# A change to a kernel

A Trainium2 kernel in raw Bass. Each change is traced through the code before it is run; then its result is given, and at the end why.

## The inputs

From the reference program:

~~~python
D_MODEL = 1024
BATCH = 1
SEQ = 512
DEPTH = 2
DEC_BATCH = 8
DEC_SEQ = 8
PAST_LEN = 2048
PAGE_SIZE = 128
N_META = 16
MLA_HEADS = 8
MLA_Q_RANK = 256
MLA_KV_RANK = 128
MLA_NOPE = 64
MLA_ROPE = 32
MLA_V = 64
MLA_SCALE = (MLA_NOPE + MLA_ROPE) ** -0.5
ROPE_THETA = 10000.0
Q_BLOCK = 128
GLA_HEADS = 4
GLA_DK = 32
GLA_DV = 64
GLA_GATE_RANK = 16
GLA_TAU = 16.0
ML_HEADS = 4
ML_DH = 64
ML_WIDTH = ML_HEADS * ML_DH
CONV_W = 4
CHUNK = 64
MIX_WIDTH = MLA_HEADS * MLA_V + GLA_HEADS * GLA_DV + ML_WIDTH
N_EXPERTS = 16
N_GROUPS = 4
E_PER_GROUP = N_EXPERTS // N_GROUPS
TOP_K = 2
D_EXPERT = 256
ALPHA = (2 * DEPTH) ** 0.25
BETA = (8 * DEPTH) ** -0.25
LN_EPS = 1e-5
RMS_EPS = 1e-6
IN_SIZES = (MLA_Q_RANK, MLA_KV_RANK, MLA_ROPE,
            GLA_HEADS * GLA_DK, GLA_HEADS * GLA_DK, GLA_HEADS * GLA_DV, GLA_GATE_RANK, GLA_HEADS * GLA_DV,
            ML_WIDTH, ML_WIDTH, ML_HEADS, ML_HEADS, ML_WIDTH)
D_IN = sum(IN_SIZES)
~~~

The reference program's inputs, by name, type and shape:

~~~text
x_prompt: float32 [1, 512, 1024]
x_sample: float32 [8, 8, 1024]
cache_kv_latent: float32 [2, 160, 128, 128]
cache_k_rope: float32 [2, 160, 128, 32]
state_gla: float32 [2, 8, 4, 32, 64]
state_mlstm_C: float32 [2, 8, 4, 64, 64]
state_mlstm_n: float32 [2, 8, 4, 64]
state_mlstm_m: float32 [2, 8, 4]
state_mlstm_conv: float32 [2, 8, 3, 256]
page_table: int32 [8, 16]
meta_tokens: float32 [16, 1024]
ln_in_g: float32 [1024]
ln_in_b: float32 [1024]
w_in: float32 [2, 1024, 1976]
mla_q_norm: float32 [2, 256]
mla_w_uq: float32 [2, 256, 768]
mla_kv_norm: float32 [2, 128]
mla_w_ukv: float32 [2, 128, 1024]
gla_w_a: float32 [2, 16, 128]
gla_b_a: float32 [2, 128]
gla_norm: float32 [2, 64]
ml_conv_w: float32 [2, 4, 256]
ml_conv_b: float32 [2, 256]
ml_w_q: float32 [2, 4, 64, 64]
ml_w_k: float32 [2, 4, 64, 64]
ml_b_i: float32 [2, 4]
ml_b_f: float32 [2, 4]
ml_norm: float32 [2, 256]
ml_skip: float32 [2, 256]
w_out: float32 [2, 1024, 1024]
ln1_g: float32 [2, 1024]
ln1_b: float32 [2, 1024]
ln2_g: float32 [2, 1024]
ln2_b: float32 [2, 1024]
router_w: float32 [1024, 16]
router_bias: float32 [16]
moe_w_gate: float32 [2, 16, 1024, 256]
moe_w_up: float32 [2, 16, 1024, 256]
moe_w_down: float32 [2, 16, 256, 1024]
~~~

## The kernel

This version passes the check below. Parts that the changes do not touch are left out, as marked.

~~~python
from contextlib import ExitStack
import numpy as np
import concourse.bass as bass
from concourse import mybir
F32 = mybir.dt.float32
I32 = mybir.dt.int32
ALU = mybir.AluOpType
ACT = mybir.ActivationFunctionType
AX = mybir.AxisListType
P = 128
D = 1024
KD = D // P
DEPTH = 2
N_META, SEQ = 16, 512
TP = N_META + SEQ
NSEQ, TS = 8, 8
T = TP + NSEQ * TS
HALF = T // 2
# ... lines 19 to 27 left out
SCALE = float((NOPE + ROPE) ** -0.5)
# ... lines 29 to 32 left out
CONV = 4
C = 66
NCH = TP // C
# ... lines 36 to 38 left out
ALPHA = float((2 * DEPTH) ** 0.25)
LN_EPS, RMS_EPS = 1e-5, 1e-6
NEG = -1.0e30
QT = 16
NQ = TP // QT
NOVER = 2 * T // P
# ... lines 45 to 52 stand in the diff
       ("ml_skip", 2), ("ln1_g", 8), ("ln1_b", 8), ("ln2_g", 8), ("ln2_b", 8)]
VROW, _n = {}, 0
for _k, _w in VEC:
    VROW[_k] = _n
    _n += DEPTH * _w
# ... lines 58 to 60 left out
VW = dict(VEC)
def shape_constants():
# ... lines 63 to 65 left out
    def put(name, a):
        nonlocal n
        a = np.asarray(a, f).reshape(a.shape[0], -1)
        full = np.zeros((P, a.shape[1]), f)
        full[:a.shape[0]] = a
        at[name] = (n, a.shape[1])
        n += a.shape[1]
        out.append(full)
# ... lines 74 to 97 left out
    put("epsln", np.full((P, 1), LN_EPS))
    put("epsrms", np.full((P, 1), RMS_EPS))
# ... lines 100 to 102 left out
    put("rowrem", np.stack([p % ROWS_PAGE + l * POOL * ROWS_PAGE for l in range(DEPTH)], 1))
# ... lines 104 to 114 left out
def build(nc, I, O, at, ncols):
    with ExitStack() as ctx:
# ... lines 117 to 119 left out
        def S(name):
            if name not in sems:
                sems[name] = ctx.enter_context(nc.semaphore(name))
            return sems[name]
# ... lines 124 to 130 left out
        bif = sb("bif", [4, 2 * DEPTH])
        routerw = sb("routerw", [P, KD, E])
        rbias = sb("rbias", [P, E])
        xT = sb("xT", [P, KD, T])
        zT = sb("zT", [P, KD, T])
        mix = sb("mix", [P, KD, T])
        wslot = sb("wslot", [P, NSLOT, KD, P])
        lnr = sb("lnr", [P, T])
        OVN = 28900
        over = sb("over", [P, OVN])
        ps = ctx.enter_context(nc.psum_tensor("ps", [P, 8, 512], F32))
        def col(name, l, k=0):
            r = VROW[name] + (l * VW[name] if name in VW else 0) + k
            return vec[:, r:r + 1]
# ... lines 145 to 147 left out
            def get(self, *dims):
                w = int(np.prod(dims))
                v = over[:, self.n:self.n + w]
                self.n += w
                assert self.n <= OVN, self.n
                if len(dims) == 2:
                    v = v.rearrange("p (a b) -> p a b", b=dims[1])
                elif len(dims) == 3:
                    v = v.rearrange("p (a b c) -> p a b c", b=dims[1], c=dims[2])
                elif len(dims) == 4:
                    v = v.rearrange("p (a b c d) -> p a b c d", b=dims[1], c=dims[2], d=dims[3])
                return v
# ... lines 160 to 167 left out
        cq = base.get(2, T)
        ckv = base.get(T)
        small = base.get(T)
        rec = Area(base.n)
        og = rec.get(2, T)
        gq, gk = og[:, 0, :], og[:, 1, :]
        gv, gr, mv, mo = (rec.get(2, T) for _ in range(4))
        mup = rec.get(2, TP + CONV - 1)
        mus = rec.get(2, NSEQ, TS + CONV - 1)
# ... lines 177 to 179 left out
        mqm = rec.get(2, 2, T)
# ... lines 181 to 185 left out
        tmp1, tmp2, gb = nd[:, 0, 0, :], nd[:, 0, 1, :], nd[:, 1, 0, :]
# ... lines 187 to 203 left out
        ig, fg, rowF, rowm, rowwp, rowe = (mix[0:4, i, :] for i in range(6))
# ... lines 205 to 228 left out
        NPB = 5
        pq = att2.get(NPB, TP)
# ... lines 231 to 242 left out
        assert 2 * KEYS_ROW * LAT <= TP * H and 2 * KEYS_ROW * ROPE <= 2 * T
        psm = att4.get(PAST + 16)
        psT = mix[:, 0:4, :].rearrange("p a b -> p (a b)")[:, 0:17 * P]
# ... lines 246 to 269 left out
        dyn = sb("dyn", [P, NOVER + 1], I32)
        bnst = sb("bnst", [P, TT, 2, 6])
        bnag = sb("bnag", [P, TT, 2])
        rstd = sb("rstd", [P, TT])
# ... lines 274 to 279 stand in the diff
            return sum(1 for c in plan[:g + 1] if c == plan[g])
        rel_sem = {"A": S("released_by_scalar"), "D": S("released_by_vector")}
        filled = S("bank_filled")
        def full(eng, key):
            eng.wait_ge(filled, index[key] + 1)
        def bank(key):
            return ps[:, index[key] % 8, :]
        def rel(ins, key, who):
            assert plan[index[key]] == who, key
            ins.then_inc(rel_sem[who], 1)
# ... lines 290 to 297 left out
        def wseq(l, what, j):
            return l * (len(CHUNKS) + KD) + (j if what == "in" else len(CHUNKS) + j)
        block_ = ctx.enter_context(nc.Block())
        @block_.tensor
        def _(pe):
# ... lines 303 to 312 left out
            def group(key, consumer):
                g = len(plan)
                plan.append(consumer)
                index[key] = g
                if g >= 8:
                    released(g - 8)
                return ps[:, g % 8, :]
            def drained(key):
                released(index[key])
            def done(ins):
                ins.then_inc(filled, 1)
            def tr(out, in_, n):
                return nc.tensor.transpose(out, in_, ident[0:n, 0:n])
            def layer_norm(n):
                for h in range(2):
                    b = group(("mean", n, h), "D")
                    for k in range(KD):
                        i = mm(b[:, 0:HALF], ones, zT[:, k, SH[h]], start=(k == 0), stop=(k == KD - 1))
                    done(i)
                for h in range(2):
                    wait("ln_squared", 2 * n + h + 1)
                    b = group(("var", n, h), "A")
                    for k in range(KD):
                        i = mm(b[:, 0:HALF], ones, xT[:, k, SH[h]], start=(k == 0), stop=(k == KD - 1))
# ... lines 337 to 339 left out
            b = group("vec", "A")
            done(tr(b[:, 0:P], vecrows[:, :], P))
            def to_features(n):
                wait("rows_normed", n + 1)
                for k in range(KD):
                    for x in range(2):
                        b = group(("xin", n, k, x), "DA"[k % 2])
# ... lines 347 to 351 left out
            for l in range(DEPTH):
                barrier(pe, "pe")
                wait("wsmall_loaded", 16 * 5 * (l + 1))
                wait("rec_zeroed", l + 1)
                for h in range(2):
                    b = group(("small", l, h), "A")
# ... lines 358 to 377 stand in the diff
                    for j in range(2):
                        for h in range(2):
                            b = group(("mqk", l, qk, j, h), "A")
                            done(mm(b[:, 0:HALF], wqk[:, qk, j, :], uc[:, j, SH[h]], start=True, stop=True))
                wait("rows_done", l + 1)
                for n, row in enumerate((rowwp, rowe)):
                    for j in range(2):
# ... lines 385 to 392 stand in the diff
                for c in range(NCH + 1):
                    smp = c == NCH
                    n = NS if smp else C
                    cs = slice(c * C, c * C + n)
                    w = 4 * n
                    b = group(("gtok", l, c), "A")
                    for q, src in enumerate((gv[:, 0, cs], gv[:, 1, cs], kt[:, cs])):
                        i = tr(b[0:n, q * P:(q + 1) * P], src, P)
                    done(i)
                    b = group(("vtok", l, c), "A")
                    for q in range(2):
                        i = tr(b[0:n, q * P:(q + 1) * P], mv[:, q, cs], P)
# ... lines 405 to 407 left out
                    b = group(("logw", l, c), "A")
# ... lines 409 to 412 left out
                    for j in range(2):
                        i = mm(b[0:n, 2 * j * n:2 * (j + 1) * n], mk[:, j, cs], mqm[:, j, :, cs], start=True, stop=True)
                    done(i)
                    b = group(("ktok", l, c), "D")
# ... lines 417 to 422 stand in the diff
                        wait("gla_state", (NCH + 1) * l + c)
                    b = group(("go", l, c), "A")
                    for hd in range(GH):
                        r = slice(64 * (hd % 2), 64 * (hd % 2) + 64)
                        o = b[r, (hd // 2) * n:(hd // 2) * n + n]
                        mm(o, gtok[0:n, hd * GV:(hd + 1) * GV], am[0:n, hd * n:(hd + 1) * n], start=True, stop=False)
                        if smp:
                            for s in range(NSEQ):
                                i = mm(o[:, s * TS:(s + 1) * TS], sgs[:, s, :], qm[:, hd, TP + s * TS:TP + (s + 1) * TS],
# ... lines 432 to 441 left out
                            if hd < GH - 1:
                                i.then_inc(S("gla_vm_read"), 1)
                    else:
                        for hd in range(GH):
# ... lines 446 to 451 stand in the diff
                        wait("ml_state", (NCH + 1) * l + c)
                    b = group(("nd", l, c), "A")
                    for hd in range(MH):
                        r = slice(64 * (hd % 2), 64 * (hd % 2) + 64)
                        j = hd // 2
                        for x in range(2):
                            o = b[r, (2 * x + j) * n:(2 * x + j + 1) * n]
                            mm(o, vaug[0:n, hd, x * DH:(x + 1) * DH], qkw[0:n, hd * n:(hd + 1) * n], start=True, stop=False)
                            if smp:
                                for s in range(NSEQ):
                                    i = mm(o[:, s * TS:(s + 1) * TS], cns[:, j, s, x * DH:(x + 1) * DH],
                                           mqw[:, j, hd % 2, TP + s * TS:TP + (s + 1) * TS], start=False, stop=(s == NSEQ - 1))
# ... lines 464 to 466 left out
                    drained(("ktok", l, c))
# ... lines 468 to 482 left out
                    else:
                        b = group(("mu", l, c), "D")
# ... lines 485 to 488 left out
                for j in range(2):
                    for h in range(2):
                        wait("gla_sq", l + 1)
                        b = group(("gn", l, j, h), "A")
                        done(mm(b[:, 0:HALF], block, qm[:, j, SH[h]], start=True, stop=True))
                wait("ml_h", l + 1)
                for j in range(2):
                    for h in range(2):
                        b = group(("mm_", l, j, h), "D")
                        done(mm(b[:, 0:HALF], block, nd[:, 0, j, SH[h]], start=True, stop=True))
# ... lines 499 to 524 left out
                for hd in range(H):
                    r = slice(64 * (hd % 2), 64 * (hd % 2) + 64)
                    if hd == 0:
                        drained(("q", l, 5, 1))
                        drained(("wukT", l, 3))
# ... lines 530 to 539 left out
                drained(("qlat", l, H - 1, 0))
                drained(("qlat", l, H - 1, 1))
                drained(("ctok", l, 8))
                barrier(pe, "pe")
                for step in range(NQ + 3):
# ... lines 545 to 575 left out
                    if step >= 3:
# ... lines 577 to 579 left out
                        drained(("pt", l, i_, (nb - 1) // 4))
# ... lines 581 to 601 left out
                def scores_of(p_):
                    cols = [slice(TP + (2 * p_ + s) * TS, TP + (2 * p_ + s + 1) * TS) for s in range(2)]
                    for s in range(2):
                        drained(("kT", l, p_, s, 3))
                        drained(("kT", l, p_, s, 2))
                        drained(("krT", l, p_, s))
# ... lines 608 to 633 left out
                def latents_of(p_):
                    drained(("psT", l, p_, 4))
                    drained(("psT", l, p_, 3))
# ... lines 637 to 653 left out
                drained(("so", l, NSEQ // 2 - 1))
# ... lines 655 to 661 left out
                drained(("omla", l, 3, 0))
                drained(("omla", l, 3, 1))
                barrier(pe, "pe")
                for m in range(KD):
                    u = wseq(l, "out", m)
                    wait(f"wslot{u % NSLOT}", 16 * (u // NSLOT + 1))
# ... lines 668 to 673 left out
                drained(("out", l, KD - 1, 1))
# ... lines 675 to 706 left out
                def up(e):
                    wait(f"wgu{e % 2}", 32 * ((l * E + e) // 2 + 1))
                    for x in range(2):
                        drained(("xg", l, e, x))
# ... lines 711 to 720 left out
                def down(e):
                    wait(f"wdn{e % 2}", 16 * ((l * E + e) // 2 + 1))
                    drained(("hT", l, e))
# ... lines 724 to 768 left out
        def prompt_pT(eng, l, i_, op, who):
# ... lines 770 to 773 left out
            for x in range(2):
# ... lines 775 to 778 left out
                full(eng, key)
# ... lines 780 to 787 left out
                rel(i, key, who)
        @block_.scalar
        def _(act):
            f_ = nc.scalar.activation
            def sig(ins, name, k=1):
                ins.then_inc(S(name), k)
            def inverse_root(key, out, scale, eps):
                full(act, key)
                rel(f_(out, bank(key)[:, 0:HALF], ACT.Ln, bias=eps, scale=scale), key, "A")
                act.drain()
                return f_(out, out, ACT.Exp, scale=-0.5)
            def copy(key, dst, src, scale=None):
                full(act, key)
                if scale is None:
                    rel(f_(dst, src, ACT.Copy), key, "A")
                else:
                    rel(f_(dst, src, ACT.Copy, scale=scale), key, "A")
            def layer_norm(n):
                for h in range(2):
                    act.wait_ge(S("ln_centred"), 2 * n + h + 1)
                    sig(f_(xT[:, :, SH[h]], zT[:, :, SH[h]], ACT.Square), "ln_squared")
                for h in range(2):
                    sig(inverse_root(("var", n, h), lnr[:, SH[h]], 1.0 / D, cst("epsln")), "ln_root")
            copy("vec", vec[:, :], bank("vec")[:, 0:P])
            act.drain().then_inc(S("vec_ready"), 1)
            def root_of_rows(n):
                act.wait_ge(S("rows_var"), n + 1)
                f_(rstd, bnag[:, :, 1], ACT.Ln, bias=cst("epsln"))
                act.drain()
                sig(f_(rstd, rstd, ACT.Exp, scale=-0.5), "rows_root")
            def to_features(n, g, b, l):
                for k in range(1, KD, 2):
                    for x in range(2):
                        key = ("xin", n, k, x)
                        full(act, key)
                        q = slice(0, 512) if x == 0 else slice(512, T)
                        rel(f_(xT[:, k, q], bank(key)[:, 0:q.stop - q.start], ACT.Identity, bias=col(b, l, k), scale=col(g, l, k)), key, "A")
            root_of_rows(0)
            to_features(0, "ln_in_g", "ln_in_b", 0)
            for l in range(DEPTH):
                barrier(act, "act")
# ... lines 829 to 849 stand in the diff
                sig(f_(rowe, rowe, ACT.Ln, bias=cst("one", 4)), "fgate_ln")
                act.wait_ge(S("ga_abs"), l + 1)
# ... lines 852 to 865 stand in the diff
                            key = ("mqk", l, qk, j, h)
                            b = bank(key)
                            if qk:
                                copy(key, mk[:, j, SH[h]], b[:, 0:HALF], DH ** -0.5)
                            else:
                                full(act, key)
                                f_(mqm[0:64, j, 0, SH[h]], b[0:64, 0:HALF], ACT.Copy)
                                rel(f_(mqm[64:128, j, 1, SH[h]], b[64:128, 0:HALF], ACT.Copy), key, "A")
                for n, dst in enumerate((wpb, enmb)):
                    for j in range(2):
                        for h in range(2):
                            copy(("spread", l, n, j, h), dst[:, j, SH[h]], bank(("spread", l, n, j, h))[:, 0:HALF])
                act.drain().then_inc(S("spread_ready"), 1)
                for c in range(NCH + 1):
                    smp = c == NCH
                    n = NS if smp else C
                    cs = slice(c * C, c * C + n)
                    copy(("gtok", l, c), gtok[0:n, :], bank(("gtok", l, c))[0:n, 0:3 * P])
                    copy(("vtok", l, c), vaug[0:n, :, 0:DH], bank(("vtok", l, c))[0:n, 0:256].rearrange("p (h v) -> p h v", h=MH))
                    key = ("logw", l, c)
                    full(act, key)
                    if c:
                        act.wait_ge(S("kws_done"), (NCH + 1) * l + c)
# ... lines 889 to 900 stand in the diff
                        i = inverse_root(("gn", l, j, h), gv[:, j, SH[h]], 1.0 / GV, cst("epsrms"))
                i.then_inc(S("gla_root"), 1)
                act.wait_ge(S("ml_centred"), l + 1)
                f_(nd[:, 1, :, :], nd[:, 0, :, :], ACT.Square).then_inc(S("ml_hsq"), 1)
# ... lines 905 to 909 left out
                for j in range(4):
                    copy(("wukT", l, j), wukT[:, j, :], bank(("wukT", l, j))[:, 0:P])
                f_(qn[:, 0:2, :], cq, ACT.Square)
                f_(sq, ckv, ACT.Square)
# ... lines 914 to 919 left out
                for m in range(6):
                    if m == 4:
                        act.wait_ge(S("ckv_done"), l + 1)
                    for h in range(2):
                        dst = qn[:, m, SH[h]] if m < 4 else qra[:, m - 4, SH[h]]
                        copy(("q", l, m, h), dst, bank(("q", l, m, h))[:, 0:HALF])
                act.drain().then_inc(S("qra_ready"), 1)
                for hd in range(H):
                    copy(("qlat", l, hd, 1), qlat[:, SH[1], hd], bank(("qlat", l, hd, 1))[:, 0:HALF])
                for t in range(9):
                    n = P if t < 4 else QT
                    copy(("ctok", l, t), ctok[0:n, t, :], bank(("ctok", l, t))[0:n, 0:LAT + ROPE])
                act.drain().then_inc(S("ctok_ready"), 1)
                barrier(act, "act")
                for step in range(NQ + 2):
                    if step < NQ:
# ... lines 936 to 941 left out
                        for x, (a, z) in enumerate(((0, min(W, 512)), (512, W))):
# ... lines 943 to 945 left out
                            full(act, key)
                            i = f_(pq[:, i_ % NPB, a:z], bank(key)[:, 0:z - a], ACT.Exp, bias=nmq[:, i_ % NPB:i_ % NPB + 1],
                                   scale=SCALE, accum_out=smq[:, i_ % NPB, x:x + 1])
                            rel(i, key, "A")
# ... lines 950 to 1022 left out
                def overflow(k, count):
                    with act.If(count > k):
# ... lines 1025 to 1028 left out
                        f_(eh[:, 0, :], ps[:, 2, 0:F], ACT.Exp, scale=-1.0).then_inc(S(f"over_exp_{l}"), 1)
                        act.wait_ge(S(f"over_down_{l}"), k + 1)
                        f_(yt[:, 0, :], ps[:, 4:6, :].rearrange("p b n -> p (b n)"), ACT.Copy).then_inc(S(f"over_y_{l}"), 1)
# ... lines 1032 to 1043 left out
        def _(dve):
            v = nc.vector
            tt, ts_, stt = v.tensor_tensor, v.tensor_scalar, v.scalar_tensor_tensor
            def sig(name):
                dve.drain().then_inc(S(name), 1)
            def copy(key, dst, src):
                full(dve, key)
                rel(v.tensor_copy(dst, src), key, "D")
            def layer_norm(n, g, b, l):
                for h in range(2):
                    key = ("mean", n, h)
                    full(dve, key)
                    z = zT[:, :, SH[h]]
                    i = stt(z, bank(key)[:, 0:HALF].unsqueeze(1).to_broadcast([P, KD, HALF]), -1.0 / D, z, ALU.mult, ALU.add)
                    rel(i, key, "D")
                    sig("ln_centred")
                for h in range(2):
                    dve.wait_ge(S("ln_root"), 2 * n + h + 1)
                    tt(xT[:, :, SH[h]], zT[:, :, SH[h]], lnr[:, SH[h]].unsqueeze(1).to_broadcast([P, KD, HALF]), ALU.mult)
                dve.drain()
                for k in range(KD):
                    ts_(xT[:, k, :], xT[:, k, :], col(g, l, k), col(b, l, k), ALU.mult, ALU.add)
                sig("ln_done")
            def one_over_one_plus(x):
                ts_(x, x, 1.0, None, ALU.add)
                dve.drain()
                v.reciprocal(x, x)
                dve.drain()
            def norm_rows(n):
# ... lines 1073 to 1082 left out
                for t in range(TT):
                    q = rows_of(t)
                    ts_(tok(t, q), tok(t, q), bnag[0:q, t, 0:1], rstd[0:q, t:t + 1], ALU.subtract, ALU.mult)
                sig("rows_normed")
            def to_features(n, g, b, l):
                for k in range(0, KD, 2):
                    for x in range(2):
                        key = ("xin", n, k, x)
                        full(dve, key)
                        q = slice(0, 512) if x == 0 else slice(512, T)
                        rel(ts_(xT[:, k, q], bank(key)[:, 0:q.stop - q.start], col(g, l, k), col(b, l, k), ALU.mult, ALU.add), key, "D")
            v.memset(bnag, 1.0)
            dve.wait_ge(S("const_loaded"), 16)
            v.tensor_copy(tokid, cst("token"))
            sig("token_ids")
            dve.wait_ge(S("x_loaded"), 16 * 5)
            norm_rows(0)
            dve.wait_ge(S("vec_ready"), 1)
# ... lines 1101 to 1113 stand in the diff
                    for k in range(CONV):
                        for o, src in zip(outs, (mup[:, c, k:k + TP], mus[:, c, :, k:k + TS])):
                            w = col("conv_w", l, 2 * k + c)
                            if k == 0:
                                ts_(o, src, w, col("conv_b", l, c), ALU.mult, ALU.add)
                            else:
# ... lines 1120 to 1138 stand in the diff
                v.tensor_tensor_scan(rowF, cst("reset", 4), fg, 0.0, ALU.mult, ALU.add)
                v.tensor_tensor_scan(rowm[:, 0:TP], fg[:, 0:TP], ig[:, 0:TP], 0.0, ALU.add, ALU.max)
                for s in range(NSEQ):
                    q = slice(TP + s * TS, TP + (s + 1) * TS)
                    v.tensor_tensor_scan(rowm[:, q], fg[:, q], ig[:, q], msS[0:4, s:s + 1], ALU.add, ALU.max)
# ... lines 1144 to 1146 left out
                tt(rowt, ig, rowF, ALU.subtract)
                v.tensor_copy(ms0[0:4, 1:NCH], rowm[:, C - 1:TP - C:C])
                dve.drain()
                tt(rowwp[:, 0:TP].rearrange("p (c t) -> p c t", c=NCH), ms0[0:4, :].unsqueeze(2).to_broadcast([4, NCH, C]),
                   rowM[:, 0:TP].rearrange("p (c t) -> p c t", c=NCH), ALU.subtract)
                tt(rowwp[:, TP:T].rearrange("p (c t) -> p c t", c=NSEQ), msS[0:4, :].unsqueeze(2).to_broadcast([4, NSEQ, TS]),
                   rowM[:, TP:T].rearrange("p (c t) -> p c t", c=NSEQ), ALU.subtract)
# ... lines 1154 to 1170 stand in the diff
                    r = slice(GK * hd, GK * hd + GK)
# ... lines 1172 to 1177 stand in the diff
                dve.wait_ge(S("spread_ready"), l + 1)
                for j in range(2):
                    tt(mqw[:, j, :, :], mqm[:, j, :, :], wpb[:, j, :].unsqueeze(1).to_broadcast([P, 2, T]), ALU.mult)
                sig("mqw_done")
                for c in range(NCH + 1):
                    smp = c == NCH
# ... lines 1184 to 1187 left out
                    full(dve, key)
                    rel(tt(am[0:n, 0:w], bank(key)[0:n, 0:w], cst("tri_s" if smp else "tri", n), ALU.mult), key, "D")
                    dve.wait_ge(S("w_ready"), (NCH + 1) * l + c + 1)
                    key = ("qk", l, c)
                    full(dve, key)
                    rel(tt(qkw[0:n, 0:w], bank(key)[0:n, 0:w], wd_[0:n, 0:w], ALU.mult), key, "D")
# ... lines 1194 to 1196 left out
                        wlast_ = ws[0:n, :].unsqueeze(2)
                    else:
                        wlast_ = wd_[0:n, 0:w].rearrange("p (h t) -> p h t", h=4)[:, :, n - 1:n]
                    key = ("ktok", l, c)
                    full(dve, key)
# ... lines 1202 to 1208 stand in the diff
                            if hd >= 2:
                                dve.wait_ge(S("gla_vm_read"), (GH - 1) * l + hd - 1)
                            tt(vm[0:n, hd % 2, :].rearrange("p (s v) -> p s v", s=NSEQ),
                               gtok[0:n, hd * GV:(hd + 1) * GV].unsqueeze(1).to_broadcast([n, NSEQ, GV]), seqm, ALU.mult)
                            sig("gla_vmask")
                        key = ("gs", l, c)
                        full(dve, key)
                        rel(tt(sgs, sgs, bank(key).rearrange("p (s v) -> p s v", s=NSEQ), ALU.add), key, "D")
                        dve.drain()
                        tt(sgs, sgs, geb[:, TP + TS - 1:T:TS].unsqueeze(2).to_broadcast([P, NSEQ, GV]), ALU.mult)
                        sig("gla_state")
                        drained_by_other(dve, ("vtok", l, c))
                        for hd in range(MH):
                            if hd == 2:
                                dve.wait_ge(S("ml_vm_read"), 2 * l + 1)
                            if hd == 3:
                                full(dve, ("mu_c", l, 0))
# ... lines 1226 to 1228 left out
                            if hd in (1, 3):
                                j = hd // 2
                                wl = wpb[:, j, TP + TS - 1:T:TS].unsqueeze(2).to_broadcast([P, NSEQ, 2 * DH])
                                full(dve, ("mu_n", l, j))
                                tt(cns[:, j, :, :], cns[:, j, :, :], wl, ALU.mult)
                                dve.drain()
                                for x, nm in enumerate(("mu_c", "mu_n")):
                                    key = (nm, l, j)
                                    cv = cns[:, j, :, x * DH:(x + 1) * DH]
                                    rel(tt(cv, cv, bank(key).rearrange("p (s v) -> p s v", s=NSEQ), ALU.add), key, "D")
                        sig("ml_state")
                    else:
                        key = ("gs", l, c)
                        full(dve, key)
                        rel(tt(sg, sg, bank(key)[:, 0:GV], ALU.add), key, "D")
                        dve.drain()
                        ts_(sg, sg, geb[:, lastc:lastc + 1], None, ALU.mult)
                        sig("gla_state")
                        key = ("mu", l, c)
                        full(dve, key)
                        b = bank(key)
                        stt(cn[:, 0, :], cn[:, 0, :], wpb[:, 0, lastc:lastc + 1], b[:, 0:P], ALU.mult, ALU.add)
                        rel(stt(cn[:, 1, :], cn[:, 1, :], wpb[:, 1, lastc:lastc + 1], b[:, P:2 * P], ALU.mult, ALU.add), key, "D")
                        sig("ml_state")
                dve.wait_ge(S("chunks_out"), l + 1)
                stt(nd[:, 1, :, :], nd[:, 1, :, :], -1.0, nd[:, 1, :, :], ALU.mult, ALU.max)
                dve.drain()
                tt(nd[:, 1, :, :], nd[:, 1, :, :], enmb, ALU.max)
                dve.drain()
# ... lines 1258 to 1276 stand in the diff
                        full(dve, key)
                        z = nd[:, 0, j, SH[h]]
                        rel(stt(z, bank(key)[:, 0:HALF], -1.0 / DH, z, ALU.mult, ALU.add), key, "D")
                sig("ml_centred")
                dve.wait_ge(S("ml_root"), l + 1)
                for j in range(2):
                    stt(mix[:, 6 + j, :], nd[:, 0, j, :], col("ml_norm", l, j), mk[:, j, :], ALU.mult, ALU.mult)
                dve.drain()
                for j in range(2):
                    stt(mix[:, 6 + j, :], uc[:, j, :], col("ml_skip", l, j), mix[:, 6 + j, :], ALU.mult, ALU.add)
                barrier(dve, "dve")
                dve.wait_ge(S("pages_table_loaded"), 16 * 8 * (l + 1))
                ts_(idx, ptab, float(ROWS_PAGE), cst("rowrem")[:, l:l + 1], ALU.mult, ALU.add)
# ... lines 1290 to 1295 left out
                for k in range(2):
                    stt(cq[:, k, :], cq[:, k, :], col("q_norm", l, k), lnr[:, :], ALU.mult, ALU.mult)
                sig("cq_done")
                stt(ckv, ckv, col("kv_norm", l), qra[:, 0, :], ALU.mult, ALU.mult)
                sig("ckv_done")
                for m in range(6, 8):
                    for h in range(2):
                        copy(("q", l, m, h), qrb[:, m - 6, SH[h]], bank(("q", l, m, h))[:, 0:HALF])
# ... lines 1304 to 1313 left out
                for a in range(4):
                    v.tensor_copy(qrM[32 * a:32 * a + 32, a, :, :], qr0[0:ROPE, TP:T, :])
                for hd in range(H):
                    copy(("qlat", l, hd, 0), qlat[:, SH[0], hd], bank(("qlat", l, hd, 0))[:, 0:HALF])
                barrier(dve, "dve")
                for step in range(NQ + 3):
                    if step < NQ:
                        i_ = step
                        W = QT * (i_ + 1)
                        sl = i_ % NPB
                        for x, (a, z) in enumerate(((0, min(W, 512)), (512, W))):
# ... lines 1325 to 1334 left out
                    if 1 <= step <= NQ:
                        i_ = step - 1
                        W = QT * (i_ + 1)
                        sl = i_ % NPB
# ... lines 1339 to 1347 left out
                        prompt_pT(dve, l, step - 2, v.tensor_copy, "D")
# ... lines 1349 to 1634 left out
        def _(sp):
            def ld(dst, src, name):
                return sp.dma_start(dst, src, allow_slow_non_contiguous=True).then_inc(S(name), 16)
            def load_slot(u):
                per = len(CHUNKS) + KD
                l, j = u // per, u % per
                if u >= NSLOT:
                    sp.wait_ge(filled, index[wlast[u - NSLOT]] + 1)
# ... lines 1643 to 1682 left out
            for l in range(DEPTH):
# ... lines 1684 to 1707 left out
                sp.wait_ge(S("gla_state"), (NCH + 1) * (l + 1))
                sp.wait_ge(S("ml_state"), (NCH + 1) * (l + 1))
# ... lines 1710 to 1805 left out
def kernel(**inputs):
# ... lines 1807 to 1813 left out
    ins["consts"] = nc.dram_tensor("in_consts", table.shape, _mybir.dt.float32, kind="ExternalInput").ap()
    for name in _INS:
        a = _np.ascontiguousarray(inputs[name])
        arrays["in_" + name] = a
        ins[name] = nc.dram_tensor("in_" + name, a.shape, _mybir.dt.from_np(a.dtype), kind="ExternalInput").ap()
# ... lines 1819 to 1823 left out
~~~

## The check

Each version is built for the chip and then run in the instruction-level simulator with its race detector on. The run must end, and the outputs must be finite and agree with the reference within bounds. A version can fail by a data race, a semaphore race, a deadlock, NaN or inf, wrong values, a read of memory that it has not written, or a refusal by the build. The simulator fills memory that was never written with NaN and refuses most reads of bytes that still belong to an earlier tile.

## Change 1, to the kernel above

~~~diff
--- before.py
+++ after.py
@@ -45,8 +45,9 @@
 NTILE = E + NOVER
 SH = [slice(0, HALF), slice(HALF, T)]
 COL = dict(cq=0, ckv=256, kr=384, gq=416, gk=544, gv=672, ga=928, gr=944, mu=1200, mv=1456, mi=1712, mo=1720)
-CHUNKS = [("cq", 0), ("cq", 1), ("ckv", 0), ("gq", 0), ("gk", 0), ("mu", 0), ("mu", 1), ("gv", 0), ("gv", 1),
-          ("gr", 0), ("gr", 1), ("mv", 0), ("mv", 1), ("mo", 0), ("mo", 1)]
+CHUNKS = [("mu", 0), ("mu", 1), ("gq", 0), ("gk", 0), ("gv", 0), ("gv", 1), ("mv", 0), ("mv", 1),
+          ("gr", 0), ("gr", 1), ("mo", 0), ("mo", 1), ("cq", 0), ("cq", 1), ("ckv", 0)]
+EARLY = 8
 NSLOT = 4
 SMALL = 104
 VEC = [("q_norm", 2), ("kv_norm", 1), ("b_a", 1), ("gla_norm", 1), ("conv_w", 8), ("conv_b", 2), ("ml_norm", 2),
@@ -274,6 +275,15 @@
         x_rows = nc.dram_tensor("x_rows", [T, D], F32, kind="Internal").ap()
         y_rows = nc.dram_tensor("y_rows", [NTILE * P, D], F32, kind="Internal").ap()
         slot_token = nc.dram_tensor("slot_token", [NTILE * P, 1], I32, kind="Internal").ap()
+        def projection(j):
+            name, part = CHUNKS[j]
+            return dict(cq=cq, gv=gv, gr=gr, mv=mv, mo=mo)[name][:, part, :] if name not in ("ckv", "gq", "gk") \
+                else dict(ckv=ckv, gq=gq, gk=gk)[name]
+        def late_halves(c):
+            n = 2 * (len(CHUNKS) - EARLY)
+            two = n - (NCH + 1)
+            first = 2 * c if c < two else two + c
+            return [(x, EARLY + (first + x) // 2, (first + x) % 2) for x in range(2 if c < two else 1)]
         plan = []
         index = {}
         def nth(g):
@@ -358,20 +368,25 @@
                     for k in range(KD):
                         i = mm(b[0:SMALL, 0:HALF], wsm[:, k, :], xT[:, k, SH[h]], start=(k == 0), stop=(k == KD - 1))
                     done(i)
-                for j, (name, part) in enumerate(CHUNKS):
+                def project(j, h):
                     u = wseq(l, "in", j)
                     wait(f"wslot{u % NSLOT}", 16 * (u // NSLOT + 1))
-                    for h in range(2):
-                        b = group(("in", l, j, h), "DA"[h] if name != "mu" else "A")
-                        for k in range(KD):
-                            i = mm(b[:, 0:HALF], wslot[:, u % NSLOT, k, :], xT[:, k, SH[h]], start=(k == 0), stop=(k == KD - 1))
-                        done(i)
+                    b = group(("in", l, j, h), "DA"[h] if CHUNKS[j][0] != "mu" else "A")
+                    for k in range(KD):
+                        i = mm(b[:, 0:HALF], wslot[:, u % NSLOT, k, :], xT[:, k, SH[h]], start=(k == 0), stop=(k == KD - 1))
+                    done(i)
                     wlast[u] = ("in", l, j, 1)
+                for j in range(2):
+                    project(j, 0)
+                    project(j, 1)
                 wait("rec_loaded", 16 * 13 * (l + 1))
                 drained(("small", l, 1))
                 for h in range(2):
                     b = group(("ga", l, h), "D")
                     done(mm(b[:, 0:HALF], wa[64:64 + GR, :], small[64:64 + GR, SH[h]], start=True, stop=True))
+                for j in range(2, EARLY):
+                    project(j, 0)
+                    project(j, 1)
                 wait("conv_done", l + 1)
                 wait("wqk_loaded", 16 * 8 * (l + 1))
                 for qk in range(2):
@@ -385,8 +400,8 @@
                         for h in range(2):
                             b = group(("spread", l, n, j, h), "A")
                             done(mm(b[:, 0:HALF], cst("pairsel", 4)[:, j * P:(j + 1) * P], row[:, SH[h]], start=True, stop=True))
-                drained(("in", l, len(CHUNKS) - 1, 0))
-                drained(("in", l, len(CHUNKS) - 1, 1))
+                drained(("in", l, EARLY - 1, 0))
+                drained(("in", l, EARLY - 1, 1))
                 wait("gla_inputs", l + 1)
                 wait("mqw_done", l + 1)
                 wait("states_ready", l + 1)
@@ -417,6 +432,8 @@
                     for q in range(2):
                         i = tr(b[0:n, q * P:(q + 1) * P], mk[:, q, cs], P)
                     done(i)
+                    late = late_halves(c)
+                    project(*late[0][1:])
                     drained(("gtok", l, c))
                     drained(("ga_s", l, c))
                     if c and not smp:
@@ -446,6 +463,8 @@
                             i = mm(b[32 * hd:32 * hd + 32, 0:GV], gtok[0:n, 2 * P + GK * hd:2 * P + GK * hd + GK],
                                    gtok[0:n, hd * GV:(hd + 1) * GV], start=True, stop=True, tile_position=(0, 32 * hd))
                     done(i)
+                    if len(late) > 1:
+                        project(*late[1][1:])
                     drained(("vtok", l, c))
                     drained(("qk", l, c))
                     if c and not smp:
@@ -829,21 +848,16 @@
                 for h in range(2):
                     copy(("small", l, h), small[0:SMALL, SH[h]], bank(("small", l, h))[0:SMALL, 0:HALF])
                 act.drain().then_inc(S("small_ready"), 1)
-                for j, (name, part) in enumerate(CHUNKS):
-                    dst = dict(cq=cq, gv=gv, gr=gr, mv=mv, mo=mo).get(name)
-                    dst = dst[:, part, :] if dst is not None else dict(ckv=ckv, gq=gq, gk=gk).get(name)
-                    if name == "mu":
-                        copy(("in", l, j, 0), mup[:, part, CONV - 1:CONV - 1 + HALF], bank(("in", l, j, 0))[:, 0:HALF])
-                        b = bank(("in", l, j, 1))
-                        full(act, ("in", l, j, 1))
-                        f_(mup[:, part, CONV - 1 + HALF:CONV - 1 + TP], b[:, 0:TP - HALF], ACT.Copy)
-                        rel(f_(mus[:, part, :, CONV - 1:], b[:, TP - HALF:HALF].rearrange("p (s t) -> p s t", s=NSEQ), ACT.Copy),
-                            ("in", l, j, 1), "A")
-                        if part == 1:
-                            act.drain().then_inc(S("mu_ready"), 1)
-                    else:
-                        copy(("in", l, j, 1), dst[:, SH[1]], bank(("in", l, j, 1))[:, 0:HALF])
-                act.drain().then_inc(S("in_half_ready"), 1)
+                for part in range(2):
+                    copy(("in", l, part, 0), mup[:, part, CONV - 1:CONV - 1 + HALF], bank(("in", l, part, 0))[:, 0:HALF])
+                    b = bank(("in", l, part, 1))
+                    full(act, ("in", l, part, 1))
+                    f_(mup[:, part, CONV - 1 + HALF:CONV - 1 + TP], b[:, 0:TP - HALF], ACT.Copy)
+                    rel(f_(mus[:, part, :, CONV - 1:], b[:, TP - HALF:HALF].rearrange("p (s t) -> p s t", s=NSEQ), ACT.Copy),
+                        ("in", l, part, 1), "A")
+                act.drain().then_inc(S("mu_ready"), 1)
+                def projected(j):
+                    copy(("in", l, j, 1), projection(j)[:, SH[1]], bank(("in", l, j, 1))[:, 0:HALF])
                 act.wait_ge(S("fgate_abs"), l + 1)
                 f_(rowe, rowe, ACT.Exp, scale=-1.0)
                 act.drain()
@@ -852,14 +866,21 @@
                 f_(tmp1, tmp1, ACT.Exp, scale=-1.0)
                 act.drain()
                 sig(f_(tmp1, tmp1, ACT.Ln, bias=cst("one")), "ga_ln")
+                projected(2)
+                projected(3)
+                act.drain().then_inc(S("in_half_ready"), 1)
                 act.wait_ge(S("conv_sum"), l + 1)
                 sig(f_(wpb, uc, ACT.Exp, scale=-1.0), "conv_exp")
+                projected(4)
                 act.wait_ge(S("rows_logs"), l + 1)
                 f_(rowwp, rowwp, ACT.Exp)
                 sig(f_(rowe, rowm, ACT.Exp, scale=-1.0), "rows_exp")
+                projected(5)
                 act.wait_ge(S("ga_cum"), l + 1)
                 f_(geb, tmp2, ACT.Exp, scale=1.0 / TAU)
                 sig(f_(gb, tmp2, ACT.Exp, scale=-1.0 / TAU), "ga_decay")
+                projected(6)
+                projected(7)
                 for qk in range(2):
                     for j in range(2):
                         for h in range(2):
@@ -889,12 +910,18 @@
                     i = f_(wd_[0:n, 0:4 * n], bank(key)[0:n, 0:4 * n], ACT.Exp)
                     rel(i, key, "A")
                     act.drain().then_inc(S("w_ready"), 1)
+                    late = late_halves(c)
+                    if late[0][2] == 1:
+                        projected(late[0][1])
                     copy(("go", l, c), og[:, :, cs], bank(("go", l, c))[:, 0:2 * n].rearrange("p (j t) -> p j t", j=2))
+                    if len(late) > 1:
+                        projected(late[1][1])
                     copy(("nd", l, c), nd[:, :, :, cs], bank(("nd", l, c))[:, 0:4 * n].rearrange("p (x j t) -> p x j t", x=2, j=2))
+                    if c == 5:
+                        f_(mix[:, 4:6, :], gr, ACT.Exp, scale=-1.0).then_inc(S("gr_exp"), 1)
+                        f_(mo, mo, ACT.Exp, scale=-1.0).then_inc(S("mo_exp"), 1)
                 act.drain().then_inc(S("chunks_out"), 1)
                 act.wait_ge(filled, index[("nd", l, NCH)] + 1)
-                f_(mo, mo, ACT.Exp, scale=-1.0).then_inc(S("mo_exp"), 1)
-                f_(mqm[:, 0, :, :], gr, ACT.Exp, scale=-1.0).then_inc(S("gr_exp"), 1)
                 f_(qm[:, 0:2, :], og, ACT.Square).then_inc(S("gla_sq"), 1)
                 for j in range(2):
                     for h in range(2):
@@ -1101,13 +1128,23 @@
             to_features(0, "ln_in_g", "ln_in_b", 0)
             for l in range(DEPTH):
                 barrier(dve, "dve")
-                for j, (name, part) in enumerate(CHUNKS):
-                    dst = dict(cq=cq, gv=gv, gr=gr, mv=mv, mo=mo).get(name)
-                    dst = dst[:, part, :] if dst is not None else dict(ckv=ckv, gq=gq, gk=gk).get(name)
-                    if name != "mu":
-                        copy(("in", l, j, 0), dst[:, SH[0]], bank(("in", l, j, 0))[:, 0:HALF])
+                def projected(j):
+                    copy(("in", l, j, 0), projection(j)[:, SH[0]], bank(("in", l, j, 0))[:, 0:HALF])
                 dve.wait_ge(S("rec_loaded"), 16 * 13 * (l + 1))
                 dve.wait_ge(S("rec_zeroed"), l + 1)
+                dve.wait_ge(S("rows_moved"), 32 * (l + 1))
+                ts_(fg, fg, bif[:, DEPTH + l:DEPTH + l + 1], None, ALU.add)
+                ts_(ig, ig, bif[:, l:l + 1], None, ALU.add)
+                dve.drain()
+                stt(rowe, fg, -1.0, fg, ALU.mult, ALU.max)
+                sig("fgate_abs")
+                for h in range(2):
+                    key = ("ga", l, h)
+                    full(dve, key)
+                    rel(ts_(gb[:, SH[h]], bank(key)[:, 0:HALF], col("b_a", l), None, ALU.add), key, "D")
+                dve.drain()
+                stt(tmp1, gb, -1.0, gb, ALU.mult, ALU.max)
+                sig("ga_abs")
                 dve.wait_ge(S("mu_ready"), l + 1)
                 for c in range(2):
                     outs = (uc[:, c, 0:TP], uc[:, c, TP:T].rearrange("p (s t) -> p s t", s=NSEQ))
@@ -1120,19 +1157,7 @@
                                 stt(o, src, w, o, ALU.mult, ALU.add)
                         dve.drain()
                 sig("conv_sum")
-                for h in range(2):
-                    key = ("ga", l, h)
-                    full(dve, key)
-                    rel(ts_(gb[:, SH[h]], bank(key)[:, 0:HALF], col("b_a", l), None, ALU.add), key, "D")
-                dve.drain()
-                stt(tmp1, gb, -1.0, gb, ALU.mult, ALU.max)
-                sig("ga_abs")
-                dve.wait_ge(S("rows_moved"), 32 * (l + 1))
-                ts_(fg, fg, bif[:, DEPTH + l:DEPTH + l + 1], None, ALU.add)
-                ts_(ig, ig, bif[:, l:l + 1], None, ALU.add)
-                dve.drain()
-                stt(rowe, fg, -1.0, fg, ALU.mult, ALU.max)
-                sig("fgate_abs")
+                projected(2)
                 dve.wait_ge(S("fgate_ln"), l + 1)
                 stt(fg, fg, 0.0, rowe, ALU.min, ALU.subtract)
                 dve.drain()
@@ -1154,17 +1179,20 @@
                 sig("rows_logs")
                 for hd in range(MH):
                     ts_(negM[:, hd, :], rowM, cst("negid", 4)[:, hd:hd + 1], None, ALU.mult)
-                dve.wait_ge(S("rows_exp"), l + 1)
-                sig("rows_done")
+                projected(3)
                 dve.wait_ge(S("ga_ln"), l + 1)
                 stt(gb, gb, 0.0, tmp1, ALU.min, ALU.subtract)
                 dve.drain()
                 v.tensor_tensor_scan(tmp2, cst("reset"), gb, 0.0, ALU.mult, ALU.add)
                 sig("ga_cum")
+                projected(4)
                 dve.wait_ge(S("conv_exp"), l + 1)
                 one_over_one_plus(wpb)
                 tt(uc, uc, wpb, ALU.mult)
                 sig("conv_done")
+                projected(5)
+                dve.wait_ge(S("rows_exp"), l + 1)
+                sig("rows_done")
                 dve.wait_ge(S("ga_decay"), l + 1)
                 dve.wait_ge(S("in_half_ready"), l + 1)
                 for hd in range(GH):
@@ -1172,6 +1200,8 @@
                     stt(qm[r, hd, :], gq[r, :], GK ** -0.5, geb[r, :], ALU.mult, ALU.mult)
                 tt(kt, gk, gb, ALU.mult)
                 sig("gla_inputs")
+                projected(6)
+                projected(7)
                 for j in range(2):
                     v.tensor_copy(cns[:, j, :, DH:2 * DH], nst[:, j, :].unsqueeze(2).to_broadcast([P, NSEQ, DH]))
                 sig("states_ready")
@@ -1202,7 +1232,17 @@
                     i = tt(kws[0:n, :, :], bank(key)[0:n, 0:256].rearrange("p (h d) -> p h d", h=MH), wlast_.to_broadcast([n, MH, DH]), ALU.mult)
                     rel(i, key, "D")
                     sig("kws_done")
+                    late = late_halves(c)
+                    if late[0][2] == 0:
+                        projected(late[0][1])
                     seqm = cst("seqmask", NS).unsqueeze(2).to_broadcast([NS, NSEQ, DH])
+                    if c == 6:
+                        dve.wait_ge(S("gr_exp"), l + 1)
+                        one_over_one_plus(mix[:, 4:6, :])
+                        tt(mix[:, 4:6, :], mix[:, 4:6, :], gr, ALU.mult)
+                    if c == 7:
+                        dve.wait_ge(S("mo_exp"), l + 1)
+                        one_over_one_plus(mo)
                     if smp:
                         drained_by_other(dve, ("gtok", l, c))
                         for hd in range(GH):
@@ -1258,19 +1298,13 @@
                 v.reciprocal(nd[:, 1, :, :], nd[:, 1, :, :])
                 dve.drain()
                 tt(nd[:, 0, :, :], nd[:, 0, :, :], nd[:, 1, :, :], ALU.mult)
-                dve.wait_ge(S("mo_exp"), l + 1)
-                one_over_one_plus(mo)
                 tt(nd[:, 0, :, :], nd[:, 0, :, :], mo, ALU.mult)
                 sig("ml_h")
-                dve.wait_ge(S("gr_exp"), l + 1)
-                sl = mqm[:, 0, :, :]
-                one_over_one_plus(sl)
-                tt(sl, sl, gr, ALU.mult)
                 dve.wait_ge(S("gla_root"), l + 1)
                 for j in range(2):
                     stt(og[:, j, :], og[:, j, :], col("gla_norm", l), gv[:, j, :], ALU.mult, ALU.mult)
                 dve.drain()
-                tt(mix[:, 4:6, :], og, sl, ALU.mult)
+                tt(mix[:, 4:6, :], mix[:, 4:6, :], og, ALU.mult)
                 for j in range(2):
                     for h in range(2):
                         key = ("mm_", l, j, h)
~~~

### Trace

1. The hunks, in order.
 - `CHUNKS` is permuted (mu, gq, gk, gv, mv, gr, mo, cq, ckv) and `EARLY = 8` is added.
 - `projection(j)` gives a destination view. `late_halves(c)` deals late halves to trips of the chunk loop.
 - PE: `project(j, h)` does one half. Chunks 0-1 come before the `rec_loaded` wait and "ga", 2-7 after them, and 8-14 inside the chunk loop. The `drained` keys become `EARLY - 1`.
 - ACT: mu comes first, `projected(2..7)` is spread among the gate work, and `in_half_ready` comes after 2 and 3. Late copies, `gr_exp` (into `mix[:, 4:6, :]`) and `mo_exp` move into the loop.
 - DVE: the rows and ga work move ahead of the convolution, `projected(j)` is interleaved, and `rows_done` is later. The sigmoids of gr and mo run at c = 6 and 7, and the tail uses `mix[:, 4:6, :]` in place of `mqm[:, 0]`.

2. Does `late_halves` cover every half once? `NCH` is 528/66 = 8, so there are nine trips; n = 2*7 = 14 and two = 5. Trips 0 to 4 give (8,0)(8,1), (9,..), (10,..), (11,..), (12,0)(12,1). Trips 5 to 8 have first = 5+c = 10, 11, 12, 13, hence (13,0), (13,1), (14,0), (14,1). All fourteen appear, h = 0 before h = 1. gr lands at c = 0 and 1, mo at 2 and 3, cq at 4 to 6, ckv at 7 and 8.

3. `nth(g)` counts earlier groups of the same consumer, so each consumer must release in plan order.
 - Early plan: small A A, in0 A A, in1 A A, ga D D, then in2 to in7 as D, A each, then mqk and spread on A.
 - ACT consumes small, mu parts 0 and 1, `projected(2)` to `(7)`, mqk, spread. DVE consumes ga 0 and 1, then 2 to 7. Both match.
 - Loop plan: gtok A, vtok A, ga_s, logw A, qk, ktok D, late[0], go A, gs D, late[1] A, nd A, mu D.
 - ACT: gtok, vtok, logw, `if late[0][2] == 1: projected(late[0][1])`, go, late[1], nd. DVE: ga_s, qk, ktok, `if late[0][2] == 0:`, gs, mu. Both match. `late[1]` exists only for c < 5, where its half is 1, so its consumer is A. No semaphore confusion arises here.

4. Early deadlock over the eight banks? Number the groups from small0 = 0.
 - in2 h0 is 8 and needs small0 released. in6 h0 is 16 and needs group 8, released by DVE `projected(2)`, which follows `conv_sum`; that needs `rec_loaded`, `rec_zeroed`, `mu_ready`, `rows_moved` and ga (groups 6, 7).
 - ACT waits for `fgate_abs` and `ga_abs`, now the first DVE signals, before `projected(2)`. DVE's `fgate_ln` wait follows its own `projected(2)`, and ACT sends that earlier.
 - ACT's `conv_sum`, `rows_logs` and `ga_cum` waits are met by DVE before `projected(2)`, `(3)` and `(4)` respectively.
 - DVE's `conv_exp` wait needs ACT past 2 and 3. `rows_exp` needs 4, and `ga_decay` needs 5. PE gives these without DVE passing chunk 5: group 15 needs only group 7.
 - mqk is 20 to 27 and needs groups 12 to 19. DVE's 6 and 7 come after `gla_inputs`, with no wait on mqk. No cycle in the printed engines.

5. Banks inside the loop, twelve groups per ordinary trip: late[0] at place 6 needs the previous nd. late[1] at place 9 needs vtok, nd needs ga_s, mu needs logw, and the next gtok needs qk. Each of those consumers runs before anything that waits on the new group. With one late half the spacing is shorter but the same order holds. At c = 8, late[0] = (14,1) comes before go, and ACT takes it before its go copy, so the masked state loop is not blocked.

6. Weight slots: chunk u overwrites chunk u - 4 after `filled` reaches `wlast[u - NSLOT]`. `wlast[u]` always names half 1, which is projected second. u = 14 waits for chunk 10, filled at c = 2. So SP can now be held inside the chunk loop by its slot loads. If SP put the rec, wqk or row-moving DMAs behind such loads, a cycle would result: PE now waits `rec_loaded` before chunk 2, and DVE waits `rows_moved` before its `projected(2)`. The issue order of those DMAs is left out (lines 1643 to 1707), so nothing is concluded from it. The printed `gla_state` wait on SP follows those lines.

7. Operands of the late projections: xT is read during the loop. No printed rec-phase line writes xT. The destinations gr, mo, cq, ckv were already written before the loop in the old version and read after it, so their bytes were already reserved for that interval. gq and gk alias og; both are consumed into qm and kt before `gla_inputs`, which PE awaits before the first go.

8. Early readers: `in_half_ready` now covers only chunks 2 and 3, exactly gq and gk, the ones DVE reads. The first halves of gq and gk are DVE's own, followed by drains inside `sig` and `one_over_one_plus`. PE reads gv and mv (4 to 7); `drained(("in", l, EARLY - 1, 0))` and `1` wait for both engines' releases up to chunk 7. `rel` sits on the copy itself, a completion update.

9. Are gr and mo whole when ACT reads them at c = 5? DVE writes gr's first halves at c = 0, 1 and mo's at c = 2, 3. ACT at c = 5 has passed `act.wait_ge(S("kws_done"), (NCH + 1) * l + c)`, meaning DVE's signal at c = 4, sent after a drain that follows the c = 3 copy. ACT's own last half of mo is at c = 3, and its `w_ready` drains at c = 4 and 5 follow. Ordered.

10. Does the exponent into `mix[:, 4:6, :]` destroy live rows? `mix[0:4, 4]` is rowwp and `mix[0:4, 5]` is rowe. PE reads both in the "spread" matmuls; ACT waited for `filled` on every spread key in its copies. DVE's uses of rowwp and rowe precede `rows_logs`. The printed loop lines use `wpb`, not these rows. rowt, rowM and negM, whose addresses are left out, are separate values in the printed arithmetic: rowM is read for negM after rowwp is written. No overlap is shown.

11. DVE at c = 6 waits `gr_exp` and at c = 7 `mo_exp`, each raised once per layer by the writing instruction. ACT raises both at the end of c = 5, before `w_ready` of c = 6, which DVE has already awaited. There is no hang. `one_over_one_plus` drains after each step. The multiply by gr is followed by many drains before `tt(mix[:, 4:6, :], mix[:, 4:6, :], og, ALU.mult)`, itself after a drain for og. The Trainium skill's Vector page warns that the pipeline flush does not make a same-engine read safe; explicit drains stand here.

12. Moved DVE rows: `rec_loaded` and `rows_moved` are still awaited before fg and ig are touched. gb and tmp1 lie in nd, now written before the convolution reads mup and mus; mup and mus have their own `rec.get`, while nd's definition is left out. The first nd copy by ACT comes after kt has consumed gb, via `gla_inputs`.

13. Legality: ACT and DVE read PSUM and write fp32 SBUF, from partition 0, with matching [P, 2, T] shapes. Nothing grows in SBUF, since scratch moves into mix. The tail still waits `chunks_out`, so cq and ckv (last ACT half at c = 8) are complete before their use.

14. No fault is found in the printed lines. The riskiest new access is ACT's exponent over rowwp and rowe, reading gr; it is closed by the spread copies' `filled` waits and the `kws_done` wait. What remains uncertain is the SP issue order in step 6, where a deadlock would come first if any. The forecast is a pass.

Verdict before the run: it passes the check (chance of passing: 71 in 100).

### Result

The version failed with a data race.

~~~text
RaceCondition: Single-core race (core 0)
READ(over) without proper synchronization with prior op WRITE(over) which is DVE instruction #185, but this READ is only synchronized with DVE instructions through #184.
Prior Instruction I-9138 : DVE TensorTensor out=[dt.float32@over_set+20182:[[28900, 128], [1, 1184]]] in=[dt.float32@over_set+20182:[[28900, 128], [1, 1184]], dt.float32@over_set+21366:[[28900, 128], [1, 1184]]] op=AluOpType.mult 
Current Instruction I-9139 : DVE TensorTensor out=[dt.float32@over_set+20182:[[28900, 128], [1, 1184]]] in=[dt.float32@over_set+20182:[[28900, 128], [1, 1184]], dt.float32@over_set+7104:[[28900, 128], [1, 1184]]] op=AluOpType.mult 
~~~

## Trying a fix

Both instructions in the message are DVE multiplies. The prior one, #185, writes 1184 = 2*592 columns at offset 20182, reading the same columns and those at 21366: this is `nd[:, 0]` times the reciprocal in `nd[:, 1]`. The current one reads 20182 again with 7104, which is `mo`: four T for cq, ckv and small, then two T each for og, gv, gr and mv make 12*592 = 7104. Only instructions through #184 are synchronized. The old version had `one_over_one_plus(mo)` between the two multiplies, and its drains ordered them. The change moved that call to c = 7 and left nothing in its place. A repair has to supply a wait or an explicit drain between the multiplies. The other moved sigmoid, on `mix[:, 4:6, :]`, keeps drains before each later use.

~~~diff
--- before.py
+++ after.py
@@ -1299,4 +1299,5 @@
                 dve.drain()
                 tt(nd[:, 0, :, :], nd[:, 0, :, :], nd[:, 1, :, :], ALU.mult)
+                dve.drain()
                 tt(nd[:, 0, :, :], nd[:, 0, :, :], mo, ALU.mult)
                 sig("ml_h")
~~~

The drain completes the write of `nd[:, 0]` before the multiply by `mo` reads it, and `sig("ml_h")` still drains before PE reads. It adds no wait on another engine, no count and no space. The run had already passed the first layer's chunk loop, so the weight-slot order is unlikely to deadlock there. What remains is a fault hidden behind this one, in the rest of the tail or in the second layer, through left-out lines. A pass is likely. Chance of passing: 86 in 100.

The patched version passed the check.

The pass confirms that one `dve.drain()` between the two multiplies closes the race, and that no further fault shows in either layer, the slot loads behind SP included. The patched version was not run on a chip. The patch cures the fault and keeps the whole change. The printed lines show no other place to mend.

## Why change 1 failed

The rule that decides the case: on one engine, program order does not make a read of a just-written operand safe; a drain or a semaphore wait must stand between the two. The race detector enforces it. Before the change, the `dve.drain()` calls inside `one_over_one_plus(mo)` gave that order as a side effect of a helper that worked on another tensor.

The hazard is not the simulator's alone. The Trainium skill's Vector engine page (VectorE: DVE Perf Modes) says that the engine's own pipeline flush does not make such a read safe. It reports stale same-engine reads measured on trn2, a stale tail in the case of a tile just written, and says that a semaphore between the two removes them. Whether this full-width pair would show it was not run.

The trace in hindsight. No step visited the pair. Step 1 reduced the last DVE hunk to "the tail uses `mix[:, 4:6, :]` in place of `mqm[:, 0]`". It noted that the sigmoids now run at c = 6 and 7, but did not say what the tail loses with `one_over_one_plus(mo)`. Step 11 cited the right warning, then closed with "explicit drains stand here", which holds for the mix and og operands it checked; it did not look at the neighbours of the block taken out. In the hunk only removed lines stand between the two `tt` on `nd[:, 0, :, :]`, and the helper's drains are printed too, so the race could be read before the run.

Step 14's "No fault is found in the printed lines" reports a search that missed a printed fault, and the forecast of a pass fell with it. Step 11's "ACT raises both at the end of c = 5" is right. Step 13's "The tail still waits `chunks_out`" orders ACT's copies and says nothing about DVE against itself. Step 6's open question about SP did not become a failure: the patched version, with the same reordering, passed.

To carry over. When a block containing drains is moved out of an engine's sequence, compare the instructions before it with those after it, not only the two that become neighbours: if a later one reads what an earlier one writes, a drain or semaphore wait must still stand between them.
